# A change to a kernel

A Trainium2 kernel in raw Bass. Each change is traced through the code before it is run; then its result is given, and at the end why.

## The inputs

From the reference program:

~~~python
D_MODEL = 1024
BATCH = 1
SEQ = 256
DEPTH = 2
GRID_W = 64
CTX_LEN = 256
ATTN_HEADS = 4
ATTN_HEAD_DIM = 64
ATTN_V_DIM = 2 * ATTN_HEAD_DIM
ATTN_WIDTH = ATTN_HEADS * ATTN_V_DIM
CONV_WIDTH = D_MODEL // 4
CONV_K = 3
POOL_WIDTH = D_MODEL // 4
POOL_WINDOWS = (2, 4, 8, 16)
POOL_GROUPS = len(POOL_WINDOWS)
POOL_GROUP_DIM = POOL_WIDTH // POOL_GROUPS
MIX_WIDTH = ATTN_WIDTH + CONV_WIDTH + POOL_WIDTH
D_FF = 2816
ROPE_BASE = 10000.0
Q_BLOCK = 128
N_MOD = 9
EPS = 1e-6
COL_SIZES = (ATTN_WIDTH, ATTN_WIDTH, ATTN_WIDTH, CONV_WIDTH, CONV_WIDTH, CONV_WIDTH, POOL_WIDTH)
COL_SPLITS = tuple(int(v) for v in np.cumsum(COL_SIZES)[:-1])
IN_COLS = sum(COL_SIZES)
kernel_name = "hymba_diffattn_conv_pool_macaron_dit"
_drawn_inputs = setup_inputs
def setup_inputs(seed: int = 0) -> dict:
    key = jax.random.key(seed)
    ks = jax.random.split(key, 20)
    def n(k, shape, s):
        return jax.random.normal(k, shape, jnp.float32) * s
    return {
        "x": n(ks[0], (BATCH, SEQ, D_MODEL), 1.0),
        "c": n(ks[1], (BATCH, D_MODEL), 1.0),
        "ctx": n(ks[2], (BATCH, CTX_LEN, D_MODEL), 1.0),
        "c_ctx": n(ks[3], (D_MODEL,), 1.0),
        "norm_w": 1.0 + n(ks[4], (DEPTH, 3, D_MODEL), 0.1),
        "w_mod": n(ks[5], (DEPTH, D_MODEL, N_MOD * D_MODEL), 0.5 * D_MODEL ** -0.5),
        "b_mod": n(ks[6], (DEPTH, N_MOD * D_MODEL), 0.02),
        "ffn1_w_gu": n(ks[7], (DEPTH, D_MODEL, 2 * D_FF), D_MODEL ** -0.5),
        "ffn1_w_down": n(ks[8], (DEPTH, D_FF, D_MODEL), D_FF ** -0.5),
        "ffn2_w_gu": n(ks[9], (DEPTH, D_MODEL, 2 * D_FF), D_MODEL ** -0.5),
        "ffn2_w_down": n(ks[10], (DEPTH, D_FF, D_MODEL), D_FF ** -0.5),
        "w_in": n(ks[11], (DEPTH, D_MODEL, IN_COLS), D_MODEL ** -0.5),
        "w_out": n(ks[12], (DEPTH, MIX_WIDTH, D_MODEL), MIX_WIDTH ** -0.5),
        "q_norm_w": 1.0 + n(ks[13], (DEPTH, ATTN_HEAD_DIM), 0.1),
        "k_norm_w": 1.0 + n(ks[14], (DEPTH, ATTN_HEAD_DIM), 0.1),
        "lambda_qk": n(ks[15], (DEPTH, 4, ATTN_HEAD_DIM), 0.1),
        "subln_w": 1.0 + n(ks[16], (DEPTH, ATTN_V_DIM), 0.1),
        "conv_w": n(ks[17], (DEPTH, CONV_K, CONV_WIDTH), CONV_K ** -0.5),
        "pool_w": n(ks[18], (DEPTH, POOL_GROUPS, POOL_GROUP_DIM, POOL_GROUP_DIM), POOL_GROUP_DIM ** -0.5),
        "pool_scale": 1.0 + n(ks[19], (DEPTH, POOL_WIDTH), 0.1),
    }
def setup_inputs(seed=0):
    import zlib
    import numpy as np
    out = dict(_drawn_inputs(seed))
    spreads = {}
    factors = {'q_norm_w': 5.227, 'k_norm_w': 5.438, 'lambda_qk': 8.0, 'pool_scale': 3.214}
    for name, (base, spread) in spreads.items():
        noise = np.random.default_rng([zlib.crc32(name.encode()), seed]).standard_normal(out[name].shape)
        drawn = base * np.exp(spread * noise) if base else spread * noise
        out[name] = __import__('jax').numpy.asarray(drawn.astype(out[name].dtype))
    for name, factor in factors.items():
        out[name] = (out[name] * factor).astype(out[name].dtype)
    return out
~~~

## The kernel

This version passes the check below. Parts that the changes do not touch are left out, as marked.

~~~python
import math
from contextlib import ExitStack
import numpy as np
import concourse.bass as bass
from concourse import mybir
from concourse.alu_op_type import AluOpType as ALU
F32, F32R = mybir.dt.float32, mybir.dt.float32r
ACT = mybir.ActivationFunctionType
AX = mybir.AxisListType
P = 128
D = 1024
DC = D // P
S = 256
T = 2 * S
DEPTH = 2
F_FF = 2816
FC = F_FF // P
H = 4
DH = 64
N_MOD = 9
# ... lines 21 to 29 left out
GU = 2 * FC
# ... lines 31 to 39 left out
FFN = GU + DN
MIX = VB + QKB + CB + OB
PER_LAYER = 2 * FFN + MIX
NB = DEPTH * PER_LAYER
HN = D // 2
PAIRS = DC // 2
UNITS = DEPTH * N_MOD * 2
UC = HN // P * 2
START_UNITS = 4
X_PARTS = 4
WARM = 6
SPARE_BANK = 2
EARLY_MODS = 2
ROWS_BANKS, TURN_BANKS = (5, 7), (6, 3)
UNIT_AT = {0: (4, GU // 4), 1: (16, GU // 4), 2: (27, 9)}
# ... lines 55 to 62 stand in the diff
STAT_BANK = (4, 3, 4, 3, 3, 4)
OUT_BANKS = ((4, 5, 6, 7), (0, 1, 2, 3))
TAIL = 4
XW = S + 2
COLS = {}
_at = 0
for _name, _n in (("c", DC * 2), ("norm_w", DEPTH * 3 * DC * 2), ("b_mod", DEPTH * N_MOD * DC * 2),
                  ("eps", 1), ("sel", 2), ("ones", P),
# ... lines 71 to 77 stand in the diff
EARLY = COLS["qw"][0]
NLAM = DEPTH * 4 * DH
def program(nc, wstream, wmod, cols, x_t, out):
    with ExitStack() as ctx:
        def sb(name, shape, dt=F32):
# ... lines 83 to 88 stand in the diff
        wlo = sb("wlo", [P, RING, TILES, P], F32R)
        whi = sb("whi", [P, SPL, TILES, P], F32R)
        h = sb("h", [P, DC, T])
        xh = sb("xh", [P, DC, T], F32R)
        xl = sb("xl", [P, DC, T], F32R)
        xh32 = xh[:, :, :].bitcast(F32)
        wm = sb("wm", [P, 2, 2, HN])
        K = sb("K", [P, NCOL])
        cs = sb("cs", [P, DC * 2])
        modc = sb("modc", [P, DEPTH * N_MOD, DC, 2])
        acol = sb("acol", [P, DEPTH * 3, DC, 2])
# ... lines 100 to 112 stand in the diff
        sil = shared_b[:, 0:2 * T].rearrange("p (a t) -> p a t", a=2)
        af = shared_b[:, 2 * T:4 * T].rearrange("p (a t) -> p a t", a=2)
        lnv = shared_b[:, 0:T]
        rstd = shared_b[:, T:2 * T]
        xt = shared_b[:, 2 * T:4 * T].rearrange("p (a t) -> p a t", a=4)
        rstd_last = shared_b[:, T + S:2 * T]
        gu_last = af[:, :, S:T]
        hidden = ExitStack()
        ah = hidden.enter_context(nc.sbuf_tensor("ah", [P, FC * T], F32R))
        al = hidden.enter_context(nc.sbuf_tensor("al", [P, FC * T], F32R))
        hidden.close()
# ... lines 124 to 128 left out
        wm0 = wm0_place.enter_context(nc.sbuf_tensor("wm0", [P, DC, 2, 2 * HN], F32))
        wm0_rows = wm0_place.enter_context(nc.sbuf_tensor("wm0_rows", [P, 2, EARLY_MODS * P], F32))
        lamk = wm0_place.enter_context(nc.sbuf_tensor("lamk", [P, NLAM], F32))
# ... lines 132 to 136 left out
        kq = sb("kq", [P, 8, T])
        vt = sb("vt", [P, 4, T])
# ... lines 139 to 142 left out
        cx = sb("cx", [P, 8, T])
        sqk = sb("sqk", [P, 2, T])
        lnk = sb("lnk", [P, T])
        rq = sb("rq", [P, 2, T])
        shf = sb("shf", [P, S])
        rot = sb("rot", [P, S])
        prob = sb("prob", [P, 2, 2, T])
        att = sb("att", [P, 3, T])
        difT = sb("difT", [P, 2, 4, P])
        of = sb("of", [P, 4, H, P])
        pad0 = sb("pad0", [P, 2, PW])
        pad1 = sb("pad1", [P, 2, PW])
        cu = sb("cu", [P, 2, 2, S + 2])
        cy = sb("cy", [P, 2, S])
        nmax = sb("nmax", [P, 2, 2, 2])
        lsum = sb("lsum", [P, 2, 2, 2])
        linv = sb("linv", [P, 2, 2, 2])
        nlin = sb("nlin", [P, 2, 2])
        srow = sb("srow", [P, 2, 2, 8])
        ps = ctx.enter_context(nc.psum_tensor("ps", [P, 8, T], F32))
        def col(name, i=0, n=1):
            a = COLS[name][0] + i
            assert i + n <= COLS[name][1]
            return K[:, a:a + n]
# ... lines 167 to 170 left out
        lo_done = sem("lo_done")
        block_done = sem("block_done")
        wm_in = [sem(f"wm_in{i}") for i in range(2)]
        cs_done = sem("cs_done")
        cols2_in = sem("cols2_in")
        wm0_in = [sem(f"wm0_in{d}") for d in range(DC)]
        rows_zero = sem("rows_zero")
        rows_done = sem("rows_done")
        rows_out = sem("rows_out")
        start_turned = sem("start_turned")
# ... lines 181 to 189 stand in the diff
        sq_done = sem("sq_done")
        ssq_done = sem("ssq_done")
        stat_done = sem("stat_done")
        ln_done = sem("ln_done")
        rstd_done = sem("rstd_done")
        xt_done = sem("xt_done")
        xh_done = sem("xh_done")
        xl_done = sem("xl_done")
        silu_done = sem("silu_done")
        mul_done = sem("mul_done")
# ... lines 200 to 279 left out
        def ntile(l):
            return T if l == 0 else S
        NT = [4, 2]
        TB = [0, 4]
        def stat_bank(b):
            return 6 + b % 2 if b < 6 else b - 6
        def value_copied(t):
            return (6, 5, 4, 7).index(4 + t)
        def idle_bank(p):
            return 6 + (p // 2 + 1) % 2
# ... lines 290 to 296 stand in the diff
        @block.sync
        def _(sp):
            sp.dma_start(K[:, 0:EARLY], cols[:, 0:EARLY]).then_inc(cols_in, 16)
            xs, k = x_t.rearrange("(c p) t -> p c t", p=P), DC // X_PARTS
            for i in range(X_PARTS):
                sp.dma_start(h[:, k * i:k * (i + 1), :], xs[:, k * i:k * (i + 1), :]).then_inc(x_in[i], 16)
            def load(n):
                sp.dma_start(raw[:, n % RING, :], wstream[n]).then_inc(raw_in[n % RING], 16)
            def start_piece(d):
                sp.dma_start(wm0[:, d, :, :], wmod[2 * d:2 * d + 2].rearrange("r p n -> p r n")).then_inc(wm0_in[d], 16)
            load(0)
            start_piece(0)
            start_piece(1)
            load(1)
            start_piece(2)
            start_piece(3)
            load(2)
            for d in range(4, DC):
                start_piece(d)
            load(3)
# ... lines 317 to 322 stand in the diff
            for d in range(DC):
                sp.wait_ge(h_done, h_count(5, d, 0))
                sp.dma_start(out[d * P:(d + 1) * P, :], h[:, d, 0:S]).then_inc(out_sem, 16)
            sp.wait_ge(out_sem, 16 * DC)
        @block.gpsimd
        def _(pool):
            u0 = START_UNITS * PAIRS
            pool.wait_ge(wm0_in[DC - 1], 16)
            for c in range(2):
                pool.dma_start(wm[:, c, :, :].rearrange("p a n -> p (a n)"), wmod[u0 + c]).then_inc(wm_in[c], 16)
            def loads(a, b):
                with pool.Fori(a, b) as i:
                    for c in range(2):
                        pool.wait_ge(wm_used, i * 2 + (c - 1 - u0))
                        pool.dma_start(wm[:, c, :, :].rearrange("p a n -> p (a n)"),
                                       wmod[bass.ds(i * 2 + c, 1)].rearrange("a p n -> p (a n)"))\
                            .then_inc(wm_in[c], 16)
            def zeros(l):
                pool.wait_ge(evac, EV[l] + 1)
                pool.memset(cu[:, :, :, :], 0.0)
                pool.memset(pad0[:, :, :], 0.0)
                pool.memset(pad1[:, :, :], 0.0).then_inc(pads_zero, 1)
                pool.wait_ge(pooled_done, 2 * l + 1)
                pool.memset(pad0[:, :, :], 0.0)
                pool.memset(pad1[:, :, :], 0.0).then_inc(pads_zero, 1)
# ... lines 348 to 353 left out
            after_mix = (LATE_UNIT + 1) * PAIRS // 2 + 1
            loads(u0 // 2 + 1, after_mix)
            zeros(0)
            conv_pool_low(0)
            loads(after_mix, UNITS * PAIRS // 2)
            zeros(1)
            conv_pool_low(1)
        @block.scalar
        def _(act):
# ... lines 363 to 371 left out
            def silu(f, j, n0, w):
# ... lines 373 to 375 left out
                act.activation(sil[:, j % 2, 0:w], ps[:, gu_bank(f, 2 * j), 0:w], ACT.Silu).then_inc(silu_done, 1)
            def hidden_high(f, j, w):
                act.wait_ge(mul_done, FC * f + j + 1)
                high = ah[:, j * T:j * T + w] if f < 3 else ah_last[:, j * w:(j + 1) * w]
                act.activation(high, af[:, j % 2, 0:w], ACT.Copy).then_inc(ah_done, 1)
            def ffn(l, st):
                f = 2 * l + (st == 2)
                n0 = PER_LAYER * l + (0 if st == 0 else FFN + MIX)
                m = 3 * l + st
                w = width(m)
                for j in range(FC):
# ... lines 387 to 392 stand in the diff
                for b in range(HALF):
                    split_next(n0 + GU + b)
                for d in range(JOINT):
                    square(m + 1, d)
                ln_exp_tables()
                if f == 0:
                    act.wait_ge(lam_red, 1)
                    act.activation(lamc[:, :, 2:4], lamc[:, :, 0:2], ACT.Exp).then_inc(lam_exp, 1)
                nd = n0 + GU + HALF
                for b in range(HALF - TAIL):
# ... lines 403 to 407 left out
            def ffn_last():
# ... lines 409 to 411 left out
                for j in range(FC):
# ... lines 413 to 424 left out
                    act.activation(sil[:, j % 2, 0:w], gu_last[:, 0, :], ACT.Silu, bias=srow[:, j % 2, 0, 0:1])\
                        .then_inc(silu_done, 1)
                hidden_high(f, FC - 1, w)
                for b in range(DN - TAIL):
                    split_next(n0 + GU + b)
# ... lines 430 to 443 left out
            def root(m, s):
                a, g = slice(s * S, (s + 1) * S), 2 * m + s + 1
                act.wait_ge(stat_done, stat_count(m, s))
                act.activation(lnv[:, a], ps[:, STAT_BANK[m], a], ACT.Ln, bias=col("eps"), scale=1.0 / D)\
# ... lines 448 to 450 left out
            def high(m, s, d):
# ... lines 452 to 454 left out
                act.activation(xh[:, d, s * S:(s + 1) * S], xt[:, (g - 1) % 4, :], ACT.Identity,
                               bias=modc[:, N_MOD * l + 3 * st, d, s:s + 1]).then_inc(xh_done, 1)
# ... lines 457 to 473 left out
            def mixer(l):
# ... lines 475 to 477 left out
                def lnexp(c):
# ... lines 479 to 482 left out
                    act.activation(lnk[:, 0:wid(c)], ps[:, stat_bank(c), 0:wid(c)], ACT.Ln, bias=col("eps"),
# ... lines 484 to 505 left out
                def unit_exp(k):
# ... lines 507 to 512 left out
                    for b in range(2):
                        for j in range(len(hds)):
                            keys = slice(j * wk, (j + 1) * wk)
                            ins = act.activation(prob[:, u % 2, b, keys], ps[:, 2 * (u % 2) + b, keys], ACT.Exp,
                                                 bias=nmax[:, u % 2, b, j:j + 1],
                                                 accum_out=lsum[:, u % 2, b, j:j + 1])
# ... lines 519 to 536 left out
                def tile_rstd(t, p):
# ... lines 538 to 543 left out
                    act.activation(lnk[:, :], ps[:, idle_bank(p), :], ACT.Ln, bias=col("eps"), scale=1.0 / P)\
# ... lines 545 to 604 left out
                else:
                    act.wait_ge(mod_col, UNITS)
                    act.activation(xh_last[:, :, S:XW], modc[:, N_MOD + 6, :, :], ACT.Copy).then_inc(shift_hi, 1)
# ... lines 608 to 612 left out
                    act.activation(lnv[:, 0:S], ps[:, STAT_BANK[m], 0:S], ACT.Ln, bias=col("eps"), scale=1.0 / D)\
# ... lines 614 to 617 left out
            act.activation(cs[:, :], col("c", 0, DC * 2), ACT.Silu).then_inc(cs_done, 1)
# ... lines 619 to 632 left out
            act.activation(lnv[:, :], ps[:, STAT_BANK[0], :], ACT.Ln, bias=col("eps"), scale=1.0 / D)\
# ... lines 634 to 653 left out
            for l in range(DEPTH):
# ... lines 655 to 660 left out
        def _(dve):
            steps = [0]
            def own(ins):
                steps[0] += 1
                ins.then_inc(dve_step, 1)
                dve.wait_ge(dve_step, steps[0])
            def split(n):
                dve.wait_ge(hi_done, n + 1)
                dve.tensor_tensor(wlo[:, n % RING, :, :].rearrange("p a b -> p (a b)"), raw[:, n % RING, :],
                                  whi[:, n % SPL, :, :].rearrange("p a b -> p (a b)").bitcast(F32), ALU.subtract)\
                    .then_inc(lo_done, 1)
            def split_next(n):
# ... lines 673 to 706 stand in the diff
                    .then_inc(mul_done, 1)
            def hidden_low(f, j, w):
                dve.wait_ge(ah_done, FC * f + j + 1)
                dst = slice(j * T, j * T + w) if f < 3 else slice(j * w, (j + 1) * w)
                high, low = (ah[:, dst], al[:, dst]) if f < 3 else (ah_last[:, dst], al_last[:, dst])
                dve.tensor_tensor(low, af[:, j % 2, 0:w], high.bitcast(F32), ALU.subtract).then_inc(al_done, 1)
            def gate_columns(m):
                l, st = divmod(m, 3)
                dve.wait_ge(mod_col, 2 * (N_MOD * l + 3 * st + 3))
                own(dve.tensor_scalar(gcol[:, m, :, :], modc[:, N_MOD * l + 3 * st + 2, :, :],
                                      1.0 if st == 1 else 0.5, None, ALU.mult))
            def update(m, d, bank, s=None):
                for v in range(streams(m + 1)) if s is None else (s,):
                    ins = dve.scalar_tensor_tensor(h[:, d, v * S:(v + 1) * S], ps[:, bank, v * S:(v + 1) * S],
                                                   gcol[:, m, d, v:v + 1], h[:, d, v * S:(v + 1) * S],
                                                   ALU.mult, ALU.add)
                ins.then_inc(h_done, 1)
            def add_square(m, d, s=None):
# ... lines 725 to 731 left out
                else:
                    dve.wait_ge(ssq_done, add_count(m, d, q) - 1)
                    dve.tensor_tensor(ssq[:, a:b], ssq[:, a:b], sq[:, d % 2, a:b], ALU.add).then_inc(ssq_done, 1)
            def scale_columns(m):
                l, st = divmod(m, 3)
                dve.wait_ge(mod_col, 2 * (N_MOD * l + 3 * st + 2))
                own(dve.scalar_tensor_tensor(
                    acol[:, m, :, :].rearrange("p a b -> p (a b)"),
                    modc[:, N_MOD * l + 3 * st + 1, :, :].rearrange("p a b -> p (a b)"), 1.0,
                    col("norm_w", m * DC * 2, DC * 2), ALU.add, ALU.mult))
            def scaled(m, s, d):
# ... lines 743 to 747 left out
                dve.scalar_tensor_tensor(xt[:, (g - 1) % 4, :], h[:, d, s * S:(s + 1) * S],
                                         acol[:, m, d, s:s + 1], rstd[:, s * S:(s + 1) * S],
                                         ALU.mult, ALU.mult).then_inc(xt_done, 1)
            def low(m, s, d):
# ... lines 752 to 754 left out
                dve.scalar_tensor_tensor(xl[:, d, s * S:(s + 1) * S], xt[:, (g - 1) % 4, :],
                                         modc[:, N_MOD * l + 3 * st, d, s:s + 1],
                                         xh[:, d, s * S:(s + 1) * S].bitcast(F32), ALU.add, ALU.subtract)\
# ... lines 758 to 799 left out
            def ffn(l, st):
# ... lines 801 to 804 left out
                u0, nu = UNIT_AT.get(f, (0, 0))
                if f == 0:
                    nu += 1
                def mods(b):
                    i, e = divmod(b - LAG, PAIRS)
                    if 0 <= i < nu:
                        mod_pair(u0 + i, e)
# ... lines 812 to 814 left out
                        hidden_low(f, j - 1, w)
                    mods(2 * j)
                    if f == 0 and j == 1:
                        dve.wait_ge(lam_in, 16)
                        lambda_sums()
                    split_next(n0 + 2 * j + 1)
                    hidden(f, j, w)
                    mods(2 * j + 1)
                hidden_low(f, FC - 1, w)
                nd = n0 + GU
# ... lines 825 to 832 stand in the diff
                scale_columns(m + 1)
                split_next(nd + HALF - 1)
                dve.wait_ge(block_done, nd + HALF)
                for d in range(JOINT):
                    update(m, d, DN_BANKS[0][d])
                    if d:
                        add_square(m + 1, d - 1)
                add_square(m + 1, JOINT - 1)
                nd += HALF
                for b in range(HALF - TAIL):
# ... lines 843 to 850 left out
            def low_last(d):
                dve.wait_ge(ha_hi, d + 1)
                dve.scalar_tensor_tensor(xl_last[:, d, 0:S], h[:, d, 0:S], acol[:, 5, d, 0:1],
                                         xh_last[:, d, 0:S].bitcast(F32), ALU.mult, ALU.subtract).then_inc(ha_lo, 1)
            def ffn_last():
# ... lines 856 to 858 left out
                rows = rstd_last.rearrange("p (o t) -> p o t", o=1).broadcast_to([P, 2, S])
                gate_columns(m)
                for j in range(FC):
# ... lines 862 to 868 left out
                    dve.tensor_tensor(gu_last, ps[:, b:b + 2, 0:S], rows, ALU.mult).then_inc(gu_scaled, 1)
# ... lines 870 to 872 left out
                    dve.scalar_tensor_tensor(af[:, j % 2, 0:w], gu_last[:, 1, :], srow[:, j % 2, 1, 0:1],
                                             sil[:, j % 2, 0:w], ALU.add, ALU.mult).then_inc(mul_done, 1)
                hidden_low(f, FC - 1, w)
                nd = n0 + GU
# ... lines 877 to 890 left out
            def conv_sum(l, c):
# ... lines 892 to 897 left out
                own(dve.tensor_tensor(u[:, :, 1:S + 1], sv(c), sv(2 + c), ALU.mult))
                own(dve.tensor_scalar(y, u[:, :, 1:S + 1], K[:, cw + 1:cw + 2], None, ALU.mult))
                own(dve.scalar_tensor_tensor(y, u[:, :, 0:S], K[:, cw:cw + 1], y, ALU.mult, ALU.add))
                own(dve.scalar_tensor_tensor(y, u[:, :, 2:S + 2], K[:, cw + 2:cw + 3], y, ALU.mult, ALU.add))
            def conv_gate(l, c):
                w = ntile(l)
                dve.wait_ge(evac, EV[l] + CQ + 7 + c)
                dve.tensor_tensor(cx[:, 4 + c, 0:w], cx[:, c, 0:w], cx[:, 4 + c, 0:w], ALU.mult).then_inc(y_done, 1)
# ... lines 906 to 911 left out
            def pool_window(l, c, k):
                ns = ntile(l) // S
                src, dst = (pad0, pad1) if k % 2 == 0 else (pad1, pad0)
# ... lines 915 to 917 left out
                own(dve.tensor_tensor(dst[:, 0:ns, lo:hi], src[:, 0:ns, lo - a:hi - a],
                                      src[:, 0:ns, lo - b:hi - b], ALU.add))
                if k >= 2 * c:
                    g = k - 2 * c
                    pr = slice(64 * g, 64 * g + 64)
                    own(dve.tensor_tensor(cy[pr, 0:ns, :], dst[pr, 0:ns, PADW:PADW + S], rc(c, ns)[pr], ALU.mult))
# ... lines 924 to 927 left out
            def pool_scale(l, c, p):
                w = ntile(l)
                dve.wait_ge(pool_mm, 2 * l + c + 1)
                dve.tensor_scalar(cx[:, 6 + c, 0:w], ps[:, idle_bank(p), 0:w], col("pscale", 2 * l + c), None, ALU.mult)\
# ... lines 932 to 935 left out
            def rope(l, b):
# ... lines 937 to 939 left out
                dve.scalar_tensor_tensor(kq[:, b, 0:wb], kq[:, b, 0:wb], col("kw", l) if b < 4 else qws[:, l:l + 1],
                                         rq[:, b % 2, 0:wb], ALU.mult, ALU.mult).then_inc(qk_used, 1)
                dve.wait_ge(qk_used, qk + 1)
                own(dve.stream_shuffle(shf[:, :], kq[:, b, 0:S], [(p + 16) % 32 for p in range(32)]))
                dve.tensor_tensor(kq[:, b, 0:S], kq[:, b, 0:S], col("cos", 0, S), ALU.mult)
                own(dve.tensor_tensor(rot[:, :], shf[:, :], col("sin", 0, S), ALU.mult))
                dve.tensor_tensor(kq[:, b, 0:S], kq[:, b, 0:S], rot[:, :], ALU.add).then_inc(qk_ready, 1)
# ... lines 947 to 951 left out
            def lambda_sums():
                for l in range(DEPTH):
                    for b in range(2):
                        a = l * 4 * DH + 2 * b * DH
                        own(dve.tensor_tensor(lamt[:, b, :], lamk[:, a:a + DH], lamk[:, a + DH:a + 2 * DH], ALU.mult))
                        own(dve.tensor_reduce(lamc[:, l, b:b + 1], lamt[:, b, :], AX.X, ALU.add))
                dve.sem_inc(lam_red, 1)
            def lambda_ends():
                own(dve.tensor_scalar(qws[:, 0:DEPTH], col("qw", 0, DEPTH), DH ** -0.5, None, ALU.mult))
                dve.wait_ge(lam_exp, 1)
                for l in range(DEPTH):
                    own(dve.tensor_tensor(lamc[:, l, 4:5], lamc[:, l, 3:4], lamc[:, l, 2:3], ALU.subtract))
                    own(dve.tensor_scalar(lamc[:, l, 5:6], lamc[:, l, 4:5], lam_init[l], None, ALU.subtract))
                    own(dve.tensor_scalar(lamc[:, l, 6:7], col("subln", l), 1.0 - lam_init[l], None, ALU.mult))
            def mixer(l):
# ... lines 967 to 984 left out
                def unit_dif(k):
# ... lines 986 to 991 left out
                    dve.tensor_scalar(nlin[:, u % 2, 0:n], linv[:, u % 2, 1, 0:n], lamc[:, l, 5:6], None, ALU.mult)
                    if u >= 3:
                        dve.wait_ge(tr_done, u - 2)
                    for j in range(n):
                        keys = slice(j * wk, (j + 1) * wk)
                        ins = dve.tensor_scalar(att[:, u % 3, keys], prob[:, u % 2, 0, keys],
                                                linv[:, u % 2, 0, j:j + 1], None, ALU.mult)
                    own(ins)
                    for j in range(n):
                        keys = slice(j * wk, (j + 1) * wk)
                        ins = dve.scalar_tensor_tensor(att[:, u % 3, keys], prob[:, u % 2, 1, keys],
                                                       nlin[:, u % 2, j:j + 1], att[:, u % 3, keys],
                                                       ALU.mult, ALU.add)
# ... lines 1005 to 1011 left out
                def tile_scale(t):
                    g = TB[l] + t
                    dve.wait_ge(orstd, g + 1)
                    flat = lambda a: a.rearrange("p h q -> p (h q)")
                    dve.scalar_tensor_tensor(flat(of[:, t, :, :]), flat(of[:, t, :, :]), lamc[:, l, 6:7],
                                             rq[:, g % 2, :], ALU.mult, ALU.mult).then_inc(os_done, 1)
# ... lines 1018 to 1083 left out
                dve.tensor_tensor(xl_last[:, :, S:XW], modc[:, N_MOD + 6, :, :], xh_last[:, :, S:XW].bitcast(F32),
# ... lines 1085 to 1096 left out
            for bank in ROWS_BANKS:
                dve.memset(ps[:, bank, 0:EARLY_MODS * P], 0.0).then_inc(rows_zero, 1)
            for d in range(ADDED):
                add_square(0, d)
            def start_columns(d):
                dve.wait_ge(start_turned, d + 1)
                turned = ps[:, TURN_BANKS[d % 2], 0:2 * EARLY_MODS].rearrange("p (a v) -> p a v", v=2)
                bias = col("b_mod", 0, EARLY_MODS * DC * 2).rearrange("p (a c v) -> p a c v", a=EARLY_MODS, v=2)
                dve.tensor_tensor(modc[:, 0:EARLY_MODS, d, :], turned, bias[:, :, d, :], ALU.add)\
                    .then_inc(start_col, 1)
                dve.wait_ge(start_col, d + 1)
                own(dve.scalar_tensor_tensor(acol[:, 0, d, :], modc[:, 1, d, :], 1.0, col("norm_w", 2 * d, 2),
                                             ALU.add, ALU.mult))
# ... lines 1110 to 1124 left out
            dve.sem_inc(mod_col, START_UNITS)
            split(3)
            for l in range(DEPTH):
                ffn(l, 0)
                mixer(l)
                if l == 0:
                    ffn(l, 2)
            ffn_last()
        @block.tensor
        def _(pe):
            def three(out_ap, hi_w, lo_w, hi_x, lo_x, start, stop):
# ... lines 1136 to 1146 stand in the diff
                    ins.then_inc(block_done, 1)
                return ins
            def first_blocks(m, n):
                for s in range(streams(m)):
                    a, b = s * S, (s + 1) * S
                    last = s == streams(m) - 1
                    for c in range(DC):
                        pe.wait_ge(xl_done, xstep(m, c, s))
                        for q in range(2):
                            if c == 0:
                                pe.wait_ge(lo_done, n + q + 1)
# ... lines 1158 to 1160 left out
                            if last and c == DC - 1:
# ... lines 1162 to 1164 left out
                    column_block(n + 2, FIRST_BANKS[m][2], a, b, last)
            def chunk_last(n, bank, c):
                return three(ps[:, bank, 0:XW], whi[:, n % SPL, c, :], wlo[:, n % RING, c, :],
                             xh_last[:, c, 0:XW], xl_last[:, c, 0:XW], c == 0, c == DC - 1)
            def ffn_last():
# ... lines 1170 to 1187 left out
                for b in range(FIRST, GU):
# ... lines 1189 to 1194 left out
                def down(hf, b, order, parts=0):
                    n = n0 + GU + HALF * hf + b
                    banks = DN_BANKS[1 - hf]
                    pe.wait_ge(lo_done, n + 1)
                    for r, d in order:
                        src = (2 * b + r) * w
                        ins = three(ps[:, banks[d], 0:w], whi[:, n % SPL, 4 * r + d, :],
                                    wlo[:, n % RING, 4 * r + d, :], ah_last[:, src:src + w], al_last[:, src:src + w],
# ... lines 1203 to 1216 left out
            def start_sums(d):
# ... lines 1218 to 1222 left out
                for c in range(DC):
                    g, w = c % 4, EARLY_MODS * P
                    ins = pe.matmul(ps[32 * g:32 * g + 2, ROWS_BANKS[d % 2], 0:w], cs[:, 2 * c:2 * c + 2],
                                    wm0[:, d, c // 4, g * w:(g + 1) * w], start=c < 4, stop=c >= 4)
                ins.then_inc(rows_done, 1)
            def start_turn(d):
# ... lines 1229 to 1231 left out
                for a in range(EARLY_MODS):
                    ins = pe.matmul(ps[:, TURN_BANKS[d % 2], 2 * a:2 * a + 2], wm0_rows[:, d % 2, a * P:(a + 1) * P],
                                    col("sel", 0, 2), start=True, stop=True)
# ... lines 1235 to 1244 left out
            def opening():
                def ones(n, w=T):
                    for _ in range(n):
                        pe.matmul(ps[:, SPARE_BANK, 0:w], col("ones", 0, P), K[:, 0:w], start=True, stop=True)
# ... lines 1249 to 1276 left out
                start_chunk(0, 3)
                start_chunk(1, 3)
                start_sums(6)
                start_chunk(2, 3)
                start_turn(6)
                start_sums(7)
                start_chunk(0, 4)
                start_turn(7)
                start_chunk(1, 4)
                start_chunk(2, 4)
# ... lines 1287 to 1305 stand in the diff
                pe.wait_ge(ssq_done, add_count(m, ADDED - 1, q))
                pe.matmul(ps[:, STAT_BANK[m], a:b], col("ones", 0, P), ssq[:, a:b], start=True, stop=False)
                pe.wait_ge(sq_done, sq_count(m, DC - 1, q))
                pe.matmul(ps[:, STAT_BANK[m], a:b], col("ones", 0, P), sq[:, (DC - 1) % 2, a:b], start=False, stop=True)\
                    .then_inc(stat_done, 1)
            def ffn(l, st):
                f = 2 * l + (st == 2)
# ... lines 1313 to 1319 stand in the diff
                else:
                    first_blocks(m, n0)
                for i in range(GU // 4):
# ... lines 1323 to 1331 stand in the diff
                    for r, d in order:
                        if hf == 0 and b == 0 and r == 0:
                            pe.wait_ge(mul_done, F0 + FC - (d < 2))
                        src = (2 * b + r) * T
                        ins = three(ps[:, banks[d], a:z], whi[:, n % SPL, 4 * r + d, :],
                                    wlo[:, n % RING, 4 * r + d, :], ah[:, src + a:src + z], al[:, src + a:src + z],
                                    b == first and r == 0, b == final and r == 1)
                        if r == 1 and d < parts:
                            ins.then_inc(part_done, 1)
                    return ins
                by_row = [(r, d) for r in range(2) for d in range(4)]
                by_bank = [(r, d) for d in range(4) for r in range(2)]
                pairs = [(r, d) for g in range(2) for r in range(2) for d in (2 * g, 2 * g + 1)]
# ... lines 1345 to 1359 stand in the diff
                pe.wait_ge(h_done, H0[m] + JOINT)
                for b in range(main, HALF - 1):
                    down(1, b, by_row, DN_BANKS[0], 0, S, first=main)
                down(1, HALF - 1, by_bank, DN_BANKS[0], 0, S, first=main, parts=4)
                pe.wait_ge(h_done, H0[m] + 2 * JOINT)
                for b in range(main, HALF - 1):
                    down(1, b, by_row, DN_BANKS[1], S, T, first=main).then_inc(block_done, 1)
                    if b == main:
                        norm_stat(m + 1, 0)
                down(1, HALF - 1, by_bank, DN_BANKS[1], S, T, first=main, parts=3).then_inc(block_done, 1)
            def mixer(l):
                n0, w = B_win[l], ntile(l)
                m = 3 * l + 1
                def stat(b):
# ... lines 1374 to 1377 left out
                    pe.matmul(ps[:, stat_bank(b), 0:wb], col("halves", 0, P), sqk[:, b % 2, 0:wb], start=True, stop=True)\
# ... lines 1379 to 1381 left out
                for b in range(FIRST, QKB):
# ... lines 1383 to 1385 left out
                    column_block(n0 + b, b % 4, 0, T if b < 4 else w)
# ... lines 1387 to 1401 left out
                def scores(k):
# ... lines 1403 to 1410 left out
                    if l == 1:
                        pe.wait_ge(qk_ready, 8 * l + H + hds[-1] + 1)
                        for b in range(2):
                            rows = slice(DH * b, DH * b + DH)
                            ins = pe.matmul(ps[:, 2 * (u % 2) + b, :], kq[rows, H + hds[0], t * P:(t + 1) * P],
                                            kq[rows, hds[0], :], start=True, stop=True)
# ... lines 1417 to 1419 left out
                    for j, hd in enumerate(hds):
                        q_hi, k_hi = kq_high(H + hd), kq_high(hd)
                        q_lo, k_lo = kql[:, H + hd, :], kql[:, hd, :]
                        for i, (q, k_) in enumerate(((q_hi, k_hi), (q_hi, k_lo), (q_lo, k_hi))):
                            for b in range(2):
                                rows = slice(DH * b, DH * b + DH)
                                ins = pe.matmul(ps[:, 2 * (u % 2) + b, j * wk:(j + 1) * wk],
                                                q[rows, t * P:(t + 1) * P], k_[rows, T - wk:T],
                                                start=i == 0, stop=i == 2)
                    ins.then_inc(score_done, 1)
                def turn(k):
# ... lines 1431 to 1436 left out
                    for j in range(4):
                        ins = pe.transpose(ps[:, 5, j * P:(j + 1) * P], att[:, u % 3, j * P:(j + 1) * P],
                                           col("ident", 0, P))
# ... lines 1440 to 1455 left out
                def tile_stat(t, p):
# ... lines 1457 to 1459 left out
                    pe.matmul(ps[:, idle_bank(p), :], col("ones", 0, P), sqk[:, g % 2, :], start=True, stop=True)\
                        .then_inc(ostat, 1)
                def pool_mix(c, p):
                    pe.wait_ge(pooled_done, 2 * l + c + 1)
                    pe.wait_ge(evac, EV[l] + CQ + p // 2)
                    pe.matmul(ps[:, idle_bank(p), 0:w], col("poolw", (2 * l + c) * P, P), cx[:, 6 + c, 0:w],
# ... lines 1466 to 1485 left out
                def out_part(d, chunks, a, b, start=False, stop=False, last=False):
# ... lines 1487 to 1491 left out
                    if last:
# ... lines 1493 to 1527 left out
                for d in range(FIRST):
                    out_part(d, range(4), w - S, w, stop=True, last=True)
                column_block(n0 + OQ + 3, 3, 0, w)
                if l == 1:
                    for d in range(JOINT, OB):
                        pe.wait_ge(h_done, h_count(m, d - 4, 0))
                        column_block(n0 + OQ + d, d % 4, 0, w)
                    return
                for s in range(2):
                    for d in range(JOINT, OB):
                        if s == 1:
                            pe.wait_ge(h_done, h_count(m, d - 4, 0))
                        half = column_block(n0 + OQ + d, OUT_BANKS[s][d % 4], s * S, (s + 1) * S, last=False)
# ... lines 1541 to 1544 left out
            for l in range(DEPTH):
# ... lines 1546 to 1550 left out
def blocks_of(w, rows_per_block, col_chunks):
    k, n = w.shape
    a = w.reshape(k // (rows_per_block * P), rows_per_block, P, n // (col_chunks * P), col_chunks * P)
    a = a.transpose(3, 0, 2, 1, 4)
    return a.reshape(-1, P, BLK)
def kernel(x, c, ctx, c_ctx, norm_w, w_mod, b_mod, ffn1_w_gu, ffn1_w_down, ffn2_w_gu, ffn2_w_down,
           w_in, w_out, q_norm_w, k_norm_w, lambda_qk, subln_w, conv_w, pool_w, pool_scale):
    import concourse.bacc as bacc
    from concourse.bass_utils import run_bass_kernel_spmd
    f = lambda a: np.asarray(a)
    stream = []
    for l in range(DEPTH):
        def ffn_blocks(gu, dn):
            g = blocks_of(f(gu)[l], DC, 1)
            return [np.stack([g[:FC], g[FC:]], 1).reshape(-1, P, BLK), blocks_of(f(dn)[l], 2, 4)]
        stream += ffn_blocks(ffn1_w_gu, ffn1_w_down)
        wi = f(w_in)[l]
        W, C = 4 * P, 2 * P
        q, k, v, cb, cc, cxx, pu = (wi[:, a:b] for a, b in
                                    ((0, W), (W, 2 * W), (2 * W, 3 * W), (3 * W, 3 * W + C),
                                     (3 * W + C, 3 * W + 2 * C), (3 * W + 2 * C, 3 * W + 3 * C),
                                     (3 * W + 3 * C, 3 * W + 4 * C)))
        stream += [blocks_of(a, DC, 1) for a in (k, q)] + [blocks_of(v, 2, 4)]
        stream += [blocks_of(a, DC, 1) for a in (pu, cc, cxx, cb)]
        stream += [blocks_of(f(w_out)[l], DC, 1)]
# ... lines 1576 to 1583 stand in the diff
        a = a.reshape(-1, DC, P).transpose(2, 0, 1)
        return np.repeat(a[..., None], 2, -1).reshape(P, -1)
    nf = DH // 4
    inv = 10000.0 ** (-np.arange(nf, dtype=np.float32) / nf)
    t = np.arange(S)
    ang = np.stack([(t // GRID_W)[:, None] * inv, (t % GRID_W)[:, None] * inv], 1).astype(np.float32)
    cos = np.repeat(np.cos(ang)[:, :, None], 2, 2).reshape(S, DH).T
    sin = np.stack([-np.sin(ang), np.sin(ang)], 2).reshape(S, DH).T
    win = np.repeat(np.array(WINDOWS), DH)[:, None]
    cnt = np.minimum(t + win // 2, S) - np.maximum(t - win // 2, 0)
    pw = np.zeros((DEPTH, 2, P, P), np.float32)
    for g in range(4):
        a = slice(64 * (g % 2), 64 * (g % 2) + 64)
        pw[:, g // 2, a, a] = f(pool_w)[:, g]
    pieces = {
        "c": np.stack([f(c)[0], f(c_ctx)], -1).reshape(DC, P, 2).transpose(1, 0, 2).reshape(P, -1),
        "norm_w": two(f(norm_w)),
        "b_mod": two(f(b_mod)),
        "qw": np.tile(f(q_norm_w).T, (2, 1)),
        "kw": np.tile(f(k_norm_w).T, (2, 1)),
        "subln": f(subln_w).T,
# ... lines 1605 to 1611 stand in the diff
        "rcnt": (1.0 / cnt).reshape(2, P, S).transpose(1, 0, 2).reshape(P, -1),
        "ones": np.ones((P, P)),
        "halves": np.kron(np.eye(2), np.ones((DH, DH))),
# ... lines 1615 to 1626 stand in the diff
    program(nc, aps["wstream"], aps["wmod"], aps["cols"], aps["x_t"], out)
    r = run_bass_kernel_spmd(nc, [arrays], core_ids=[0])
    return np.ascontiguousarray(r.results[0]["out_t"].T)[None]
~~~

## The check

Each version is built for the chip and then run in the instruction-level simulator with its race detector on. The run must end, and the outputs must be finite and agree with the reference within bounds. A version can fail by a data race, a semaphore race, a deadlock, NaN or inf, wrong values, a read of memory that it has not written, or a refusal by the build. The simulator fills memory that was never written with NaN and refuses most reads of bytes that still belong to an earlier tile.

## Change 1, to the kernel above

~~~diff
--- before.py
+++ after.py
@@ -55,8 +55,6 @@
 LATE_UNIT = 15
 LAG = 4
 SET_ENDS = {0: 16, 1: 27, 2: 36}
-ROWS_AT = (8, 7, 7)
-ROWS_BANK, TURN_BANK = 5, 4
 DN_BANKS = ((0, 1, 2, 3), (4, 6, 7, 5))
 FIRST = 3
 FIRST_BANKS = ((0, 1, 2), (0, 1, 2), (5, 6, 7), (0, 1, 2), (0, 1, 2), (0, 1, 2))
@@ -71,7 +69,7 @@
                   ("qw", DEPTH), ("kw", DEPTH), ("subln", DEPTH), ("conv", DEPTH * 2 * 3),
                   ("pscale", DEPTH * 2),
                   ("cos", S), ("sin", S), ("rcnt", 2 * S), ("halves", P),
-                  ("ident", P), ("poolw", DEPTH * 2 * P), ("pick", 64)):
+                  ("ident", P), ("poolw", DEPTH * 2 * P)):
     COLS[_name] = (_at, _n)
     _at += _n
 NCOL = _at
@@ -83,6 +81,7 @@
             return ctx.enter_context(nc.sbuf_tensor(name, shape, dt))
         def sem(name):
             return ctx.enter_context(nc.semaphore(name))
+        cb = sb("cb", [P, 2, D])
         ring = ExitStack()
         raw = ring.enter_context(nc.sbuf_tensor("raw", [P, RING, BLK], F32))
         ring.close()
@@ -100,13 +99,13 @@
         gcol = sb("gcol", [P, DEPTH * 3, DC, 2])
         lamc = sb("lamc", [P, DEPTH, 8])
         qws = sb("qws", [P, 16])
-        mrows = sb("mrows", [P, P])
+        sb("align", [P, P + 64])
         heads = ExitStack()
         qh = heads.enter_context(nc.sbuf_tensor("qh", [P, 3, T], F32R))
         kh = heads.enter_context(nc.sbuf_tensor("kh", [P, 4, T], F32R))
         heads.close()
         shared_a = sb("shared_a", [P, 3 * T])
-        macc = shared_a[:, 0:2 * HN].rearrange("p (v n) -> p v n", v=2)
+        products = shared_a[:, 0:D]
         sq = shared_a[:, 0:2 * T].rearrange("p (a t) -> p a t", a=2)
         ssq = shared_a[:, 2 * T:3 * T]
         shared_b = sb("shared_b", [P, 4 * T])
@@ -181,9 +180,8 @@
         start_col = sem("start_col")
         wm_used = sem("wm_used")
         mod_acc = sem("mod_acc")
-        mod_sum = sem("mod_sum")
-        mod_rows = sem("mod_rows")
-        mod_turned = sem("mod_turned")
+        cb_in = sem("cb_in")
+        cb_done = sem("cb_done")
         mod_col = sem("mod_col")
         part_done = sem("part_done")
         h_done = sem("h_done")
@@ -290,7 +288,7 @@
         def gu_bank(f, b):
             return FIRST_BANKS[3 * (f // 2) + 2 * (f % 2)][b] if b < FIRST else b % 4
         def unit_steps(u):
-            return 2 * DC * (u - START_UNITS)
+            return 2 * PAIRS * (u - START_UNITS)
         B_win = [PER_LAYER * l + FFN for l in range(DEPTH)]
         lam_init = [0.8 - 0.6 * math.exp(-0.3 * l) for l in range(DEPTH)]
         block = ctx.enter_context(nc.Block())
@@ -317,6 +315,8 @@
             sp.dma_start(K[:, EARLY:NCOL], cols[:, EARLY:NCOL]).then_inc(cols2_in, 16)
             sp.dma_start(lamk[:, :], cols[:, NCOL:NCOL + NLAM]).then_inc(lam_in, 16)
             load(4)
+            sp.dma_start(cb[:, :, :].rearrange("p v k -> p (v k)"), cols[:, NCOL + NLAM:NCOL + NLAM + 2 * D])\
+                .then_inc(cb_in, 16)
             for n in range(RING, NB):
                 sp.wait_ge(block_done, n - RING + 1)
                 load(n)
@@ -387,6 +387,9 @@
                     split_next(n0 + 2 * j)
                     if j:
                         hidden_high(f, j - 1, w)
+                    if f == 0 and j == 1:
+                        act.wait_ge(cb_in, 16)
+                        act.activation(cb[:, :, :], cb[:, :, :], ACT.Silu).then_inc(cb_done, 1)
                     split_next(n0 + 2 * j + 1)
                     silu(f, j, n0, w)
                 hidden_high(f, FC - 1, w)
@@ -673,34 +676,22 @@
                 if n + SPL < NB:
                     split(n + SPL)
             def mod_pair(u, p):
-                base = unit_steps(u)
-                if p == 0:
-                    dve.wait_ge(mod_sum, u)
+                n = unit_steps(u) + 2 * p
+                if n == 0:
+                    dve.wait_ge(cb_done, 1)
                 dve.wait_ge(wm_in[p % 2], 16 * (((u - START_UNITS) * PAIRS + p) // 2 + 1))
-                for r in range(2):
-                    c = 2 * p + r
-                    for v in range(2):
-                        sc = cs[:, 2 * c + v:2 * c + v + 1]
-                        src, acc = wm[:, p % 2, r, :], macc[:, v, :]
-                        if c == 0:
-                            ins = dve.tensor_scalar(acc, src, sc, None, ALU.mult)
-                        else:
-                            dve.wait_ge(mod_acc, base + 2 * c + v - 1)
-                            ins = dve.scalar_tensor_tensor(acc, src, sc, acc, ALU.mult, ALU.add)
-                        ins.then_inc(mod_acc, 1)
-                dve.wait_ge(mod_acc, base + 4 * p + 4)
+                flat = modc[:, :, :, :].rearrange("p a b c -> p (a b c)")
+                for v in range(2):
+                    at = u * UC + 2 * p + v
+                    rows = wm[:, p % 2, :, :].rearrange("p a n -> p (a n)")
+                    dve.scalar_tensor_tensor(rows if v else products, rows, 1.0, cb[:, v, :], ALU.mult, ALU.mult,
+                                             accum_out=flat[:, at:at + 1]).then_inc(mod_acc, 1)
+                dve.wait_ge(mod_acc, n + 2)
                 dve.sem_inc(wm_used, 1)
-            def mod_rows_out(f):
-                dve.wait_ge(mod_sum, SET_ENDS[f])
-                dve.tensor_copy(mrows[:, :], ps[:, ROWS_BANK, 0:P]).then_inc(mod_rows, 1)
             def mod_columns(f):
                 u0, n = UNIT_AT[f][0], SET_ENDS[f] - UNIT_AT[f][0]
-                dve.wait_ge(mod_turned, f + 1)
-                turned = ps[:, TURN_BANK, 0:P].rearrange("p (j u v) -> p u j v", j=HN // P, v=2)[:, 0:n, :, :]
-                bias = col("b_mod", u0 * UC, n * UC).rearrange("p (u j v) -> p u j v", u=n, v=2)
                 flat = modc[:, :, :, :].rearrange("p a b c -> p (a b c)")[:, u0 * UC:(u0 + n) * UC]
-                dve.tensor_tensor(flat.rearrange("p (u j v) -> p u j v", u=n, v=2), turned, bias, ALU.add)\
-                    .then_inc(mod_col, n)
+                dve.tensor_tensor(flat, flat, col("b_mod", u0 * UC, n * UC), ALU.add).then_inc(mod_col, n)
             def hidden(f, j, w):
                 dve.wait_ge(silu_done, FC * f + j + 1)
                 dve.tensor_tensor(af[:, j % 2, 0:w], sil[:, j % 2, 0:w], ps[:, gu_bank(f, 2 * j + 1), 0:w], ALU.mult)\
@@ -825,8 +816,6 @@
                 for b in range(HALF - 1):
                     split_next(nd + b)
                     mods(GU + b)
-                    if nu and b == ROWS_AT[f]:
-                        mod_rows_out(f)
                 if nu:
                     mod_columns(f)
                 gate_columns(m)
@@ -1136,11 +1125,9 @@
                 pe.matmul(out_ap, hi_w, hi_x, start=start, stop=False)
                 pe.matmul(out_ap, hi_w, lo_x, start=False, stop=False)
                 return pe.matmul(out_ap, lo_w, hi_x, start=False, stop=stop)
-            def column_block(n, bank, a, b, last=True, between=None):
+            def column_block(n, bank, a, b, last=True):
                 pe.wait_ge(lo_done, n + 1)
                 for c in range(DC):
-                    if c == 2 and between:
-                        between()
                     ins = three(ps[:, bank, a:b], whi[:, n % SPL, c, :], wlo[:, n % RING, c, :],
                                 xh[:, c, a:b], xl[:, c, a:b], c == 0, c == DC - 1)
                 if last:
@@ -1287,19 +1274,6 @@
                 for d in range(5, DC):
                     for q in range(FIRST):
                         start_chunk(q, d)
-                pe.sem_inc(mod_sum, START_UNITS)
-            def mod_sums(f, u):
-                pe.wait_ge(mod_acc, unit_steps(u + 1))
-                for v in range(2):
-                    r = 2 * (u - UNIT_AT[f][0]) + v
-                    for j in range(HN // P):
-                        ins = pe.matmul(ps[32 * j:32 * j + 32, ROWS_BANK, 0:P], col("pick", 31 - r, 32),
-                                        macc[:, v, j * P:(j + 1) * P], start=r == 0,
-                                        stop=u + 1 == SET_ENDS[f] and v == 1)
-                ins.then_inc(mod_sum, 1)
-            def mod_turn(f):
-                pe.wait_ge(mod_rows, f + 1)
-                pe.transpose(ps[:, TURN_BANK, 0:P], mrows[:, :], col("ident", 0, P)).then_inc(mod_turned, 1)
             def norm_stat(m, s=None):
                 a, b = (0, width(m)) if s is None else (s * S, s * S + S)
                 q = s or 0
@@ -1313,7 +1287,6 @@
                 m = 3 * l + st
                 n0 = PER_LAYER * l + (0 if st == 0 else FFN + MIX)
                 w = width(m)
-                u0, nu = UNIT_AT.get(f, (0, 0))
                 F0 = FC * f
                 if m == 0:
                     opening()
@@ -1323,9 +1296,7 @@
                     for e in range(FIRST if i == 0 else 0, 4):
                         if e % 2 == 0 and i:
                             pe.wait_ge(mul_done, F0 + 2 * i + e // 2 - 1)
-                        sums = e == 1 and 2 <= i <= nu + 1
-                        column_block(n0 + 4 * i + e, e, 0, w,
-                                     between=(lambda u=u0 + i - 2: mod_sums(f, u)) if sums else None)
+                        column_block(n0 + 4 * i + e, e, 0, w)
                 def down(hf, b, order, banks, a=0, z=w, first=0, final=HALF - 1, parts=0):
                     n = n0 + GU + HALF * hf + b
                     pe.wait_ge(lo_done, n + 1)
@@ -1345,15 +1316,6 @@
                 for b in range(HALF):
                     pe.wait_ge(al_done, F0 + 2 * b + 2)
                     down(0, b, pairs if b == 0 else by_row, DN_BANKS[0]).then_inc(block_done, 1)
-                    if nu == GU // 4 and b in (1, 5):
-                        mod_sums(f, u0 + nu - 2 + b // 4)
-                    if f == 0 and b == 8:
-                        mod_sums(f, LATE_UNIT)
-                    if nu and b == ROWS_AT[f] + 1:
-                        mod_turn(f)
-                if nu:
-                    pe.wait_ge(mod_col, SET_ENDS[f])
-                    pe.wait_ge(mod_rows, f + 1)
                 main = HALF - TAIL
                 for b in range(main):
                     down(1, b, by_row, DN_BANKS[1], final=main - 1).then_inc(block_done, 1)
@@ -1576,8 +1538,8 @@
         stream += ffn_blocks(ffn2_w_gu, ffn2_w_down)
     wstream = np.concatenate(stream)
     assert wstream.shape[0] == NB
-    wmod = np.ascontiguousarray(f(w_mod).reshape(DEPTH, PAIRS, 2, P, 2 * N_MOD, HN).transpose(0, 4, 1, 3, 2, 5)
-                                .reshape(UNITS * PAIRS, P, 2 * HN))
+    wmod = np.ascontiguousarray(f(w_mod).reshape(DEPTH, D, 2 * N_MOD, PAIRS, P).transpose(0, 2, 3, 4, 1)
+                                .reshape(UNITS * PAIRS, P, D))
     early = f(w_mod)[0][:, 0:EARLY_MODS * D].reshape(2, DC // 2, P, EARLY_MODS, DC, P).transpose(4, 0, 2, 1, 3, 5)
     wmod[0:2 * DC] = early.reshape(2 * DC, P, 2 * HN)
     def two(a):
@@ -1605,7 +1567,6 @@
         "conv": f(conv_w).reshape(DEPTH, 3, 2, P).transpose(3, 0, 2, 1).reshape(P, -1),
         "pscale": f(pool_scale).reshape(DEPTH * 2, P).T,
         "eps": np.full((P, 1), EPS),
-        "pick": np.repeat((np.arange(64) == 31)[None], P, 0),
         "sel": np.stack([np.arange(P) % 32 == v for v in range(2)], 1),
         "cos": np.tile(cos, (2, 1)),
         "sin": np.tile(sin, (2, 1)),
@@ -1615,12 +1576,13 @@
         "ident": np.eye(P),
         "poolw": pw.transpose(2, 0, 1, 3).reshape(P, -1),
     }
-    cols = np.zeros((P, NCOL + NLAM), np.float32)
+    cols = np.zeros((P, NCOL + NLAM + 2 * D), np.float32)
     for name, (a, n) in COLS.items():
         cols[:, a:a + n] = pieces[name]
-    cols[:, NCOL:] = f(lambda_qk).reshape(1, -1)
+    cols[:, NCOL:NCOL + NLAM] = f(lambda_qk).reshape(1, -1)
+    cols[:, NCOL + NLAM:] = np.concatenate([f(c)[0].reshape(-1), f(c_ctx).reshape(-1)])
     x_t = np.ascontiguousarray(np.concatenate([f(x)[0], f(ctx)[0]]).T)
-    nc = bacc.Bacc("TRN2", target_bir_lowering=False, num_devices=1)
+    nc = bacc.Bacc("TRN2", target_bir_lowering=False, num_devices=1, dynamic_dma_scratch_size=8192)
     arrays = {"wstream": wstream, "wmod": wmod, "cols": cols, "x_t": x_t}
     aps = {n: nc.dram_tensor(n, a.shape, F32, kind="ExternalInput").ap() for n, a in arrays.items()}
     out = nc.dram_tensor("out_t", (D, S), F32, kind="ExternalOutput").ap()
~~~

### Trace

1. The diff, hunk by hunk.
   - `ROWS_AT`, `ROWS_BANK`, `TURN_BANK` and the `pick` columns go, so `NCOL` shrinks by 64.
   - New tile `cb` [P, 2, D]; `mrows` [P, 128] becomes an unused `align` [P, 192]; `macc` becomes `products`, a view of `shared_a`.
   - Semaphores `mod_sum`, `mod_rows`, `mod_turned` go; `cb_in`, `cb_done` come.
   - `unit_steps` becomes `2 * PAIRS * (u - START_UNITS)`.
   - SP loads `cb`; ACT applies Silu to it at f = 0, j = 1.
   - `mod_pair` becomes two `scalar_tensor_tensor` with `accum_out` into `modc`; `mod_columns` adds the bias in place.
   - PE loses `mod_sums`, `mod_turn`, `between`, and the waits on `mod_col` and `mod_rows` before the second down half.
   - Host: `wmod` is laid out anew, `cols` grows by 2 * D, and the DMA scratch is set to 8192.

2. Space. `cb` adds 2 * 1024 * 4 = 8192 bytes per partition. `K` loses 64 * 4 = 256, and `align` against `mrows` gains 64 * 4 = 256, net zero. The Trainium skill's SBUF page puts the descriptor scratch at 16 KiB per partition; with 8192 given, 8192 bytes come free. Sum of changes: 8192 + 256 - 256 - 8192 = 0. The fit therefore matches the passing version. The total cannot be formed, since lines are left out. Pool DMAs stay 128 rows of 4 KiB with at most two in flight, about 9 descriptors per side per engine each, so half the scratch is ample.

3. Aliases. `heads` is opened and closed just before `shared_a`, so `qh` overlays `shared_a`. `align` keeps the distance from `K` to that point. `cb` is allocated before `ring` on `ctx` and never released, so no later allocation overlays it.

4. Host layout of `wmod`. `reshape(DEPTH, D, 18, 4, P).transpose(0, 2, 3, 4, 1)` gives index u * 4 + p with u = 18l + half-block, each [P columns, D rows]. Row q of block (u, p) is weight column u * 512 + p * 128 + q of its layer. The early blocks overwrite entries 0 to 15, units 0 to 3, as before; 2 * HN = D = 1024, so the shapes match.

5. Destination column. `at = u * UC + 2 * p + v` with UC = 8. For u = 4, p = 0, v = 0: 32, which is modulation 2, chunk 0, stream 0 (16 per modulation). For u = 15, p = 3, v = 1: 127, modulation 7, chunk 7, stream 1. For u = 35, p = 3, v = 1: 287, the last of 18 * 16. All inside `modc`.

6. `cb` contents. `cols[:, NCOL + NLAM:]` is `c[0]` then `c_ctx` on every partition; the DMA flattens `"p v k -> p (v k)"`. So v = 0 is c and v = 1 is c_ctx, the order in piece `"c"`. The lambda slice is now bounded by `NCOL + NLAM`, and SP's `lamk` read uses the same bounds.

7. Is `cb` ready at its first read? SP issues it before the ring loop, with no wait printed in front. ACT waits `cb_in` 16, runs Silu in place, and increments `cb_done`. DVE's first pair is b = LAG = 4, thus j = 2, with n = unit_steps(4) + 0 = 0, and waits `cb_done` 1. ACT reaches its line at j = 1, after `hidden_high(f, 0, w)`, which needs only `mul_done` 1 from DVE's j = 0. There is no cycle.

8. `mod_acc` counts. Pair (4, 0): n = 0, two increments, wait 2. Pair (4, 3): n = 6, wait 8. Pair (5, 0): n = 8, wait 10. Pair (16, 0): n = 96, wait 98, with 12 units * 8 = 96 done. Pair (35, 3): n = 254, wait 256. Only DVE increments, and each wait equals the full total.

9. Trip counts. For f = 0, nu = 12, pairs run at b = 4 to 51. The GU loop gives 0 to 43 and the down loop GU + 0 to GU + HALF - 2. With FC = 22 and two rows per down block HALF is 11, so it reaches 53. f = 1 ends at 47, f = 2 at 39. All pairs precede `mod_columns(f)`.

10. `wm` reuse. v = 0 reads `rows` and writes `products`; v = 1 reads `rows` and writes it in place. Could v = 1 overwrite what v = 0 still reads? VectorE is strict FIFO on the Trainium skill's tensor-engine page, and its vector page says a next op does not start until the pipe empties, though an op that is not held starts earlier. Its stale-data warning concerns read after write, which is absent: v = 1 reads neither `products` nor v = 0's accumulator column. With elements streamed in the same order, one FIFO engine likely keeps the older reads ahead of this write; no wait between the two shows it. The refill waits `wm_used`, incremented after `mod_acc` n + 2: chunk 18 needs 1, chunk 65 needs 48, and 48 pairs are used by set 0's end. That closes the DMA side.

11. `products` against `sq`, both `shared_a[:, 0:1024]`. The footprint equals the old `macc`. First write at j = 2: `hidden` of j = 0 has needed `silu_done`, hence gate blocks, hence xl of both streams, hence the statistic that read `sq`. At the end, each pair's wait sees both ops complete before DVE goes on to `update`, whose `h_done` lets squares follow (the body of `square` is left out). PE no longer reads this region.

12. Do the removed PE waits guard anything else? They protected banks 4 and 5, `DN_BANKS[1]`, against DVE reading turned rows and row sums. Both readers are gone. Among the remaining users, bank 4 as statistic bank is read by ACT's Ln ahead of xl; at f = 1 bank 5 holds first block 0, whose readers precede `mul_done`, waited from i = 1 on. Banks 6 and 7 never had the removed waits.

13. `mod_columns`. `flat` is read and written in place after the last `mod_acc` wait, so accumulators have landed. n = 12, 11, 9 takes `mod_col` from 4 to 16, 27, 36, enough for the waits of `gate_columns` and `scale_columns` that follow. Bias slice `u0 * UC, n * UC` shares the (u, chunk, stream) order from `two`. ACT's concurrent bias reads of `modc` lie in earlier sets.

14. Operand legality. Both inputs are fp32 SBUF from partition 0, the scalar is an immediate, the outputs are [P, 1024], `accum_out` is [P, 1] fp32. The Trainium skill does not say how this builder spells the accumulator for that instruction; the printed call sums in0 * 1.0 * cb.

15. Leftover names. No printed line after the change uses `mod_sum`, `mod_rows`, `mod_turned`, `mrows`, `macc` or `pick`; left-out lines are not guessed at.

16. Forecast: no fault is found. The riskiest access is the in-place write of `rows` by v = 1 behind v = 0's read, with no wait between the two; toward the DMA it is closed by `dve.wait_ge(mod_acc, n + 2)`. The version should pass.

Verdict before the run: it passes the check (chance of passing: 82 in 100).

### Result

The version passed the check. It also gave the right result on a Trainium2 chip.

## Why change 1 passed

A near version failed with a data race:

~~~text
RaceCondition: Single-core race (core 0)
WRITE(shared_a) without proper synchronization with prior op WRITE(shared_a) which is DVE instruction #79, but this WRITE is only synchronized with DVE instructions through #76.
[cut]
~~~

From that version to this one:

~~~diff
--- before.py
+++ after.py
@@ -684,7 +684,7 @@
                 for v in range(2):
                     at = u * UC + 2 * p + v
-                    dve.scalar_tensor_tensor(products, wm[:, p % 2, :, :].rearrange("p a n -> p (a n)"), 1.0,
-                                             cb[:, v, :], ALU.mult, ALU.mult, accum_out=flat[:, at:at + 1])\
-                        .then_inc(mod_acc, 1)
+                    rows = wm[:, p % 2, :, :].rearrange("p a n -> p (a n)")
+                    dve.scalar_tensor_tensor(rows if v else products, rows, 1.0, cb[:, v, :], ALU.mult, ALU.mult,
+                                             accum_out=flat[:, at:at + 1]).then_inc(mod_acc, 1)
                 dve.wait_ge(mod_acc, n + 2)
                 dve.sem_inc(wm_used, 1)
~~~

The tightest place is the pair of `scalar_tensor_tensor` in `mod_pair`: nothing waits between v = 0 and v = 1, and only `accum_out` is wanted, so the full-width outputs are waste. What keeps it right is `rows if v else products`. The two instructions then write different buffers, `shared_a` and the `wm` slot. The next v = 0 write to `products` comes after `dve.wait_ge(mod_acc, n + 2)`, which covers both earlier instructions.

In the near version both trips wrote `products`. The message fits: a WRITE(shared_a) whose prior WRITE(shared_a) is "DVE instruction #79", while the wait reached only "#76". Likely #79 is the v = 0 trip and the blamed write is v = 1 of the same pair; the message does not print that pair's lines.

The rule comes from the message: two writes of the same bytes on the Vector engine need a completion wait or an explicit drain between them, program order being too little. The in-place write leaves a write after v = 0's read of `rows`, on the same engine; the checker's pass and the chip result accept it here. The vector page's measured stale cases are reads after writes and do not state this order. The near version on a chip is not run; none of the printed lines of `mod_pair` reads `products`.

The trace in hindsight. The forecast was right. Step 10 decided it by following v = 1's write into `rows` behind v = 0's read. It did not say that separate outputs also remove an unordered double write of `products`, which is what the near run hit; step 11 covered that buffer only between pairs and against `sq`.

Step 12 is false in "Banks 6 and 7 never had the removed waits": the removed waits stood before the loop of `down(1, b, by_row, DN_BANKS[1], ...)`, whose banks are 4, 6, 7 and 5. The conclusion stands, since the removed readers used only banks 4 and 5.

Step 11 is false in "PE no longer reads this region": `norm_stat` still reads `sq[:, (DC - 1) % 2, a:b]`, which lies in the same bytes as `products`, and `qh` overlays them too. Only PE's reads of `macc` are gone; the order that step 11 gives between `products` and `sq` is still needed.

Step 4's "weight column u * 512 + p * 128 + q of its layer" holds for layer 0 only; with u = 18l + half-block, the column within layer l is (u - 18l) * 512 + p * 128 + q. The layout itself is as the step's reshape gives it.

Step 10's same-order streaming was an inference. Steps 11 and 15 rested partly on left-out lines. The pass settles the space sum of step 2 and the accumulator operand of step 14.

To carry over. When back-to-back Vector instructions are kept only for their accumulator, check where their discarded full outputs land: two of them into one scratch buffer with no completion wait or explicit drain between is a write-after-write race to the checker.
